# A change to a kernel

A Trainium2 kernel in raw Bass. Each change is traced through the code before it is run; then its result is given, and at the end why.

## The inputs

From the reference program:

~~~python
D_MODEL = 1024
BATCH = 1
SEQ = 256
DEPTH = 1
CHUNK = 64
Q_BLOCK = 128
SB_HEAD_DIM = 64
SB_HEADS = D_MODEL // 128
SB_WIDTH = SB_HEADS * SB_HEAD_DIM
SSM_WIDTH = D_MODEL // 2
SSM_GROUP = 16
SSM_GROUPS = SSM_WIDTH // SSM_GROUP
SSM_STATE = 64
N_MEM = 256
XA_HEADS = 4
XA_HEAD_DIM = D_MODEL // XA_HEADS
D_FF = 11 * D_MODEL // 4
CONV_WIDTH = 3
RMS_EPS = 1e-6
IN_WIDTH = 3 * SB_WIDTH + SSM_WIDTH + 2 * D_MODEL
D_MIX = D_MODEL
D_MLSTM = D_MIX // 2
N_MLSTM_HEADS = 4
DH_MLSTM = D_MLSTM // N_MLSTM_HEADS
CONV_W = 4
D_GMLP = D_MIX - D_MLSTM
N_GMLP_GROUPS = 8
DG_GMLP = D_GMLP // N_GMLP_GROUPS
GMLP_BLOCK = 128
D_IN = 4 * D_MLSTM + 2 * N_MLSTM_HEADS + 2 * D_GMLP
N_EXPERT_GROUPS = 4
EXPERTS_PER_GROUP = 8
N_EXPERTS = N_EXPERT_GROUPS * EXPERTS_PER_GROUP
TOP_K = 2
D_FF_EXPERT = 512
MOE_BLOCK = 128
EPS = 1e-6
_drawn_inputs = setup_inputs
def setup_inputs(seed=0):
    out = dict(first_inputs(seed))
    for name, value in second_inputs(seed + 1).items():
        if name != "x":
            out[name + "_2"] = value
    return out
def setup_inputs(seed=0):
    import zlib
    import numpy as np
    out = dict(_drawn_inputs(seed))
    spreads = {}
    factors = {'b_gate': 7.304,
     'ssm_a_re': 8.0,
     'ssm_b_re': 3.189,
     'ssm_b_im': 3.04,
     'ssm_c_re': 2.862,
     'ssm_c_im': 2.847,
     'ssm_b_glu': 6.614,
     'ffn_conv_b': 4.994,
     'norm1_g_2': 3.528,
     'b_igate_2': 8.0,
     'g_mlstm_out_2': 4.148,
     'g_gmlp_v_2': 8.0,
     'b_spatial_2': 8.0,
     'g_gmlp_out_2': 6.251,
     'norm2_g_2': 4.044,
     'b_router_group_2': 8.0,
     'b_router_expert_2': 4.932,
     'final_g_2': 2.917}
    for name, (base, spread) in spreads.items():
        noise = np.random.default_rng([zlib.crc32(name.encode()), seed]).standard_normal(out[name].shape)
        drawn = base * np.exp(spread * noise) if base else spread * noise
        out[name] = __import__('jax').numpy.asarray(drawn.astype(out[name].dtype))
    for name, factor in factors.items():
        out[name] = (out[name] * factor).astype(out[name].dtype)
    return out
~~~

## The kernel

This version passes the check below. Parts that the changes do not touch are left out, as marked.

~~~python
from contextlib import ExitStack
import numpy as np
import concourse.bass as bass
from concourse import mybir
ALU = mybir.AluOpType
ACT = mybir.ActivationFunctionType
F32 = mybir.dt.float32
I32 = mybir.dt.int32
F32R = mybir.dt.float32r
AX = mybir.AxisListType
P = 128
D = 1024
T = 256
KT = D // P
TT = T // P
RING = 6
SPLIT_RING = 4
UNIT = 8 * P
# ... lines 19 to 21 left out
STILES = 16
XH = 4
FT = 22
# ... lines 25 to 27 left out
EG = 8
# ... lines 29 to 39 left out
UNITS = []
# ... lines 41 to 46 left out
UNITS += [("xq", i) for i in range(8)] + [("xo", i) for i in range(8)]
for i in range(FT + 2):
    if i < FT:
        UNITS += [("fg", i), ("fv", i)]
    if i >= 2:
        UNITS += [("dn", i - 2)]
UNITS += [("v2", i) for i in range(4)] + [("qk2", i) for i in range(8)] + [("o2", i) for i in range(4)]
UNITS += [("vg", i) for i in range(4)] + [("ug", i) for i in range(4)] + [("out2", i) for i in range(8)]
LEFT = [("xk", i) for i in range(8)] + [("xv", i) for i in range(4)] + [("gate", i) for i in range(16)]
# ... lines 56 to 59 left out
assert not LEFT
# ... lines 61 to 68 stand in the diff
COLS = {}
for name, width in (("mix_pre", 8), ("mix_post", 8), ("xa_pre", 8), ("xa_post", 8), ("mem", 8), ("ffn_pre", 8),
                    ("ffn_post", 8), ("norm1", 8), ("norm2", 8), ("final", 8), ("b_gate", 16), ("d", 4),
                    ("b_glu", 4), ("conv0", 44), ("conv1", 44), ("conv2", 44), ("conv_b", 44), ("qk0", 8),
                    ("qk1", 8), ("qk2", 8), ("qk3", 8), ("g_mlstm", 4), ("g_v", 4), ("g_gmlp", 4)):
    COLS[name] = sum(w for _, w in COLS.values()), width
NCOLS = sum(w for _, w in COLS.values())
NORMS = ["mix_pre", "mem", "mix_post", "xa_pre", "xa_post", "ffn_pre", "ffn_post", "norm1", "norm2", "final"]
# ... lines 77 to 80 left out
    def bank(self, key):
        return self.banks[self.at[key] % len(self.banks)]
    def claim(self, pe, key):
        before = self.at[key] - len(self.banks)
# ... lines 85 to 90 left out
def program(nc, dram, out):
    with ExitStack() as ctx:
# ... lines 93 to 96 left out
        ring_at = nc.sbuf_base + -nc.sbuf_base % 32
        ring = sb("ring", [P, RING, UNIT])
# ... lines 99 to 106 stand in the diff
        tri = sb("tri", [P, P])
        before = sb("before", [P, P])
# ... lines 109 to 120 left out
        arena_at = nc.sbuf_base + -nc.sbuf_base % 32
        arena = sb("arena", [P, 31136])
        bbd = sb("bbd", [P, 2, 4, P])
        def view(start, *shape, parts=P):
            n = int(np.prod(shape))
            v = arena[0:parts, start:start + n]
            if len(shape) == 1:
                return v
            names = "abcd"[:len(shape)]
            sizes = {names[i]: shape[i] for i in range(len(shape))}
# ... lines 131 to 145 stand in the diff
        m1, m2, vr, wr = view(22528, 2, T), view(23040, 2, T), view(23552, 2, T), view(24064, 2, T)
# ... lines 147 to 153 left out
        mem = view(28160, KT, T)
        powers = view(30208, 2, 2, STILES)
        ptmp = view(30272, 6, STILES)
        ssm = view(30368, 24, STILES)
# ... lines 158 to 168 left out
        v2 = view(0, TT, 512)
        qk2 = view(1024, 8, T)
# ... lines 171 to 181 left out
        ug = view(16384, 4, T)
# ... lines 183 to 201 left out
        first = view(2680, EG)
# ... lines 203 to 222 left out
        psum = [ctx.enter_context(nc.psum_tensor(f"psum{i}", [P, 512], F32)) for i in range(8)]
        STAT = psum[7]
        landed = [sem(f"landed{i}") for i in range(RING)]
        landed += [sem(f"landed{i}") for i in range(RING, PAIR)]
        used = sem("used")
        s_x = sem("x_lower_in"), sem("x_upper_in")
        s_mem, s_cols, s_par = sem("mem_in"), sem("vectors_in"), sem("ssm_matrices_in")
# ... lines 230 to 232 left out
        hi_ready, lo_ready = sem("weights_high"), sem("weights_low")
        op32, op_high, op_low = sem("operand_ready"), sem("operand_high"), sem("operand_low")
        squares, sums, scales, spread = sem("squares_ready"), sem("sums_ready"), sem("scales_ready"), sem("spread_ready")
        scaled, rb_ready = sem("post_scaled"), sem("spread_copied")
        h_ready, x_ready = sem("h_ready"), sem("x_ready")
# ... lines 238 to 241 left out
        ssm_args, ssm_trig, ssm_ready = sem("ssm_args"), sem("ssm_trig"), sem("ssm_ready")
# ... lines 243 to 286 left out
        pb = BankRing(psum[0:4], pplan, {who: (s, 0, 1) for who, s in p_freed.items()})
# ... lines 288 to 321 left out
        def _(sp):
# ... lines 323 to 325 left out
            for n in range(RING):
                sp.dma_start(ring[:, n], dram["stream"][n]).then_inc(landed[n], 16)
# ... lines 328 to 334 left out
            with sp.Fori(1, DENSE // RING) as i:
                for s in range(RING):
                    sp.wait_ge(used, RING * i + (s + 1 - RING))
# ... lines 338 to 340 left out
            for s in range(RING, PAIR):
                sp.dma_start(pair_slot[s], stream[DENSE + s]).then_inc(landed[s], 16)
            for s in range(RING):
                sp.wait_ge(used, DENSE - RING + s + 1)
                sp.dma_start(pair_slot[s], stream[DENSE + s]).then_inc(landed[s], 16)
            with sp.Fori(1, PAIRS) as i:
                for s in range(PAIR):
                    sp.wait_ge(used, PAIR * i + (DENSE + s + 1 - PAIR))
# ... lines 349 to 352 left out
            with sp.If(n_rounds > 1):
                with sp.Fori(1, n_rounds) as r:
                    with sp.Fori(0, PAIRS) as i:
                        for s in range(PAIR):
                            sp.wait_ge(used, r * (NE * PER_EXPERT) + PAIR * i + (DENSE + s + 1 - PAIR))
# ... lines 358 to 365 left out
        def _(pool):
# ... lines 367 to 374 left out
            pool.dma_start(mem, dram["memT"]).then_inc(s_mem, 16)
# ... lines 376 to 382 left out
            link(pool.affine_select(out=before[:], in_=ones[:], compare_op=ALU.is_gt, fill=0.0, base=0,
# ... lines 384 to 394 left out
                                    base=-64, pattern=[[0, 1]], channel_multiplier=1))
# ... lines 396 to 408 stand in the diff
            for g in range(2):
# ... lines 410 to 412 left out
            pool.dma_start(b_if, dram["b_if"]).then_inc(s_par2, 16)
# ... lines 414 to 420 stand in the diff
            def link(ins):
# ... lines 422 to 434 stand in the diff
                    unit_used(unit(i))
                    act.activation(two(sq, i), pb.bank((key, i))[:], ACT.Square).then_inc(squares, 1)
                def gained(i):
                    for c in range(2):
                        ins = act.mul(post[:, 2 * i + c], pb.bank((key, i))[:, c * T:c * T + T],
                                      col(NORMS[norm], 2 * i + c))
# ... lines 441 to 448 left out
                weights_high(UNIT_AT[unit(3)] + 1 + SPLIT_RING)
                act.wait_ge(spread, norm + 1)
                act.copy(rb[:], STAT[:, T:2 * T]).then_inc(rb_ready, 1)
            def evict(key, unit, dst, scale=None):
                unit_used(unit)
                if scale is None:
                    act.copy(dst, pb.bank(key)[:]).then_inc(p_freed["act"], 1)
                else:
                    act.mul(dst, pb.bank(key)[:], scale).then_inc(p_freed["act"], 1)
                weights_high(UNIT_AT[unit] + 1 + SPLIT_RING)
# ... lines 459 to 461 left out
            def weights_high(end):
# ... lines 463 to 471 stand in the diff
                act.wait_ge(used, UNIT_AT[key] + 1)
            highs = [0]
            def operand_high(dst, src, n_):
                for k in range(n_):
                    highs[0] += 1
                    act.wait_ge(op32, highs[0])
# ... lines 478 to 497 stand in the diff
                evict(("q", i), ("q", 2 * i + 1), two(qT, i), HD ** -0.5)
# ... lines 499 to 502 left out
            def evict_xv(half):
                for tt in range(TT):
                    evict(("xv", 2 * half + tt), ("xv", 4 * half + 3), xv[:, tt, half * 512:half * 512 + 512])
            def filler(slot):
                for name, unit in FILLERS[slot]:
                    i = unit // 2
                    if name == "xk" and unit == 0:
                        act.wait_ge(ssm_ready, 2)
                    if name == "xk" and unit % 2:
# ... lines 512 to 523 left out
            for r in range(HEADS + 1):
# ... lines 525 to 532 left out
                if r:
                    act.wait_ge(*xb.read(("cum", r - 1)))
                    act.activation(w1, w1, ACT.Exp).then_inc(w_exp, 1)
                if r < HEADS:
                    filler(2 * r + 1)
                if r:
# ... lines 539 to 541 left out
                    act.copy(oT[lo:lo + HD, hd // 2], xb.bank(("pv", hd))[lo:lo + HD, 0:T]).then_inc(x_freed["act"], 1)
            act.wait_ge(y_freed, 4)
            act.activation(gt, yT, ACT.Square).then_inc(gelu_sq, 1)
# ... lines 545 to 547 left out
            act.wait_ge(*pb.read(("gate", 7)))
# ... lines 549 to 557 left out
            for i in range(4):
                act.wait_ge(merged_ready, i + 1)
                act.copy(two(hh, i), two(merged, i)).then_inc(merged_high, 1)
# ... lines 561 to 570 left out
            for i in range(8 + 1):
# ... lines 572 to 580 left out
                if i:
# ... lines 582 to 588 left out
                    if tt:
                        act.wait_ge(xo_done, head + 1)
                        act.copy(two(yh, head), pb.bank(("xav", head))[:]).then_inc(xo_high, 1)
# ... lines 592 to 594 left out
            for j in range(FT):
# ... lines 596 to 607 left out
                act.activation(fs[:, b, 0], acc[:, b, 0], ACT.Square).then_inc(gelu_sq, 1)
# ... lines 609 to 621 left out
            act.activation(ifr[:, 7], ifr[:, 7], ACT.Exp).then_inc(em_ready, 1)
# ... lines 623 to 636 left out
            def gelu2(g, key, unit, keep, scratch):
                unit_used(unit)
                act.copy(keep, pb.bank(key)[:])
                act.activation(scratch, pb.bank(key)[:], ACT.Square).then_inc(p_freed["act"], 1)
                act.wait_ge(gelu_in, g + 1)
                act.activation(scratch, scratch, ACT.Tanh, scale=GELU_K * GELU_C).then_inc(gelu_th, 1)
            for i in range(2):
                unit_used(("o2", 2 * i + 1))
                act.activation(two(so, i), pb.bank(("o2", i))[:], ACT.Tanh, scale=0.5).then_inc(p_freed["act"], 1)
                weights_high(UNIT_AT[("o2", 2 * i + 1)] + 1 + SPLIT_RING)
            for i in range(MH):
                act.wait_ge(dec_in, i + 1)
                act.activation(decay, decay, ACT.Exp, scale=-1.0).then_inc(dec_exp, 1)
                if i:
                    act.wait_ge(hm_ready, i)
                act.copy(emb, xb.bank(("rows", i))[:, T:2 * T]).then_inc(x_freed["act"], 1)
                weights_high(UNIT_AT[("vg", 0)] + 2 * i + 2 + SPLIT_RING)
                if i == 1:
                    for tt in range(TT):
                        gelu2(FT + 1 + tt, ("vg", tt), ("vg", 3), gv[:, tt], gvs[:, tt])
                if i == 2:
                    for tt in range(TT):
                        act.wait_ge(vb_ready, tt + 1)
                        act.activation(gvs[:, tt], gv[:, tt], ACT.Square, accum_out=vsum[:, tt:tt + 1]).then_inc(vsq, 1)
                    act.wait_ge(vsq, TT)
                if i >= 2:
                    gelu2(FT + 1 + i, ("ug", i - 2), ("ug", 2 * i - 3), two(ug, i - 2), two(ugs, i - 2))
            act.wait_ge(hm_ready, MH)
            act.activation(sq[:, 0:4], hm, ACT.Square).then_inc(hsq, 1)
            act.wait_ge(gm_ready, 1)
            act.activation(sq[:, 4:8], gm, ACT.Square).then_inc(hsq, 1)
            act.wait_ge(hsum, 1)
            operand_high(yh, h, KT)
            act.wait_ge(sums, 8)
            for i in range(4):
                weights_high(UNIT_AT[("out2", 2 * i + 1)] + 1 + SPLIT_RING)
                act.wait_ge(x_ready, 12 + i + 1)
                act.activation(two(sq, i), two(x, i), ACT.Square).then_inc(squares, 1)
            for i in range(4):
                act.wait_ge(tr_done, i + 1)
                act.copy(xtok[:, i // 2, (i % 2) * 512:(i % 2) * 512 + 512], xb.bank(("tr", i))[:]
                         ).then_inc(x_freed["act"], 1)
            act.wait_ge(rt_max, 1)
            for tt in range(TT):
                act.activation(rsm[:, tt, 8:12], lg[:, tt, 0:NG], ACT.Exp, bias=rsm[:, tt, 0:1],
                               accum_out=rsm[:, tt, 1:2]).then_inc(rt_exp, 1)
            act.wait_ge(rt_max, 2)
            act.activation(rsm[:, :, 4], rsm[:, :, 3], ACT.Exp).then_inc(rt_exp, 1)
# ... lines 685 to 688 left out
            act.copy(xg0, psum[6][:]).then_inc(xg_low, 1)
            with act.Fori(0, n_pairs) as it:
                act.wait_ge(used, it * PAIR + (DENSE + 2 * KT))
# ... lines 692 to 694 left out
                act.copy(xg0, psum[6][:]).then_inc(xg_low, 1)
                act.wait_ge(hT_done, it + 1)
                act.copy(hT.rearrange("p f c -> p (f c)"), psum[4][:]).then_inc(hT_ready, 1)
                act.wait_ge(used, it * PAIR + (DENSE + PAIR))
                act.copy(yg[:, 0:512], psum[6][:]).then_inc(yg_low, 1)
            square_input(9, x, 16)
        @block.vector
        def _(dve):
# ... lines 703 to 713 left out
            def tt_(o, a, b, op):
                return dve.tensor_tensor(o, a, b, op)
# ... lines 716 to 733 left out
            def norm_scale(norm):
                dve.wait_ge(sums, norm + 1)
                link(ts(ms[:, 0:TT], STAT[:, 0:TT], -0.5 / D, ALU.mult, -0.5 * EPS, ALU.add))
                rsqrt(TT).then_inc(scales, 1)
            def normed(norm, src, dst, done):
                dve.wait_ge(spread, norm + 1)
                for k in range(KT):
                    stt(dst[:, k], src[:, k], col(NORMS[norm], k), STAT[:, T:2 * T], ALU.mult, ALU.mult
                        ).then_inc(done, 1)
            def add_normed(norm, key):
                dve.wait_ge(rb_ready, norm // 2)
# ... lines 745 to 755 left out
            def operand_lows(dst_high, dst_low, src, made, n_, done):
                for k in range(n_ + 2):
                    if k < n_:
                        made(k).then_inc(op32, 1)
                    if k >= 2:
                        lows[0] += 1
                        dve.wait_ge(op_high, lows[0])
                        tt_(dst_low[:, k - 2], src[:, k - 2], dst_high[:, k - 2].bitcast(F32), ALU.subtract
                            ).then_inc(done, 1)
            def normed_split(norm, high=hh, low=hl):
                dve.wait_ge(spread, norm + 1)
# ... lines 767 to 775 stand in the diff
            rad, turns, ang, cang, sin, cos = ssm[:, 6], ssm[:, 7], ssm[:, 8], ssm[:, 9], ssm[:, 10], ssm[:, 11]
            lr, li, den, num = ssm[:, 12], ssm[:, 13], ssm[:, 15], ssm[:, 16]
            t1, t2, fre, fim = ssm[:, 17], ssm[:, 18], ssm[:, 19], ssm[:, 20]
            dve.wait_ge(ssm_trig, 1)
# ... lines 780 to 785 left out
            link(ts(ang, ang, 3.1415925, ALU.min, -3.1415925, ALU.max))
# ... lines 787 to 794 stand in the diff
            link(ts(num, lr, -1.0, ALU.add))
# ... lines 796 to 805 left out
            link(tt_(t1, t1, t2, ALU.subtract))
# ... lines 807 to 812 left out
            while w < T:
# ... lines 814 to 819 left out
                link(tt_(rot[:, 0, :, w:2 * w], a3, b3, ALU.subtract))
# ... lines 821 to 823 left out
                if 2 * w < T:
                    tt_(ptmp[:, 0], c_, c_, ALU.mult)
                    tt_(ptmp[:, 1], s_, s_, ALU.mult)
# ... lines 827 to 832 stand in the diff
            fr, fi = (v.unsqueeze(2).to_broadcast([P, STILES, 16]) for v in (fre, fim))
# ... lines 834 to 837 left out
            for g in range(2):
                link(tt_(cbd[64 * g:64 * g + 64, 0, :, 16 * g:16 * g + 16], a3[64 * g:64 * g + 64],
                         b3[64 * g:64 * g + 64], ALU.subtract))
            tt_(a3, craw[:, 0], fi, ALU.mult)
            link(tt_(b3, craw[:, 1], fr, ALU.mult))
            for g in range(2):
                stt(cbd[64 * g:64 * g + 64, 1, :, 16 * g:16 * g + 16], a3[64 * g:64 * g + 64], -1.0,
                    b3[64 * g:64 * g + 64], ALU.mult, ALU.subtract).then_inc(ssm_ready, 1)
# ... lines 846 to 867 left out
            def y_out(i):
                dve.wait_ge(y_done, 4 * i + 4)
                stt(yT[:, i], uT[:, i], col("d", i), STAT[:, 0:T], ALU.mult, ALU.add).then_inc(y_freed, 1)
# ... lines 871 to 902 left out
            dve.wait_ge(*pb.read(("glu", 1)))
            link(ts(gt, gt, 0.5, ALU.mult, 0.5, ALU.add))
            tt_(gt, gt, yT, ALU.mult).then_inc(ossm_ready, 1)
            def merged_rest(i):
                dve.wait_ge(merged_high, i + 1)
                tt_(two(hl, i), two(merged, i), two(hh, i).bitcast(F32), ALU.subtract).then_inc(merged_low, 1)
            for i in range(4):
                for c, key in enumerate(("ba", "bs")):
# ... lines 911 to 924 stand in the diff
                    ).then_inc(p_freed["dve"], 1)
            for i in range(8 + 1):
# ... lines 927 to 930 left out
                if i:
                    dve.wait_ge(*xb.read(("sc", i - 1)))
# ... lines 933 to 948 stand in the diff
                        ins = stt(acc[:, b, c], up[:, b, c, 4 - lag:4 - lag + T], col(f"conv{tap}", FT * c + j),
                                  acc[:, b, c], ALU.mult, ALU.add)
# ... lines 951 to 959 stand in the diff
                    dve.wait_ge(used, UNIT_AT[("dn", j - 3)] + 1)
# ... lines 961 to 974 stand in the diff
            dve.wait_ge(*xb.read(("if", 0)))
            dve.wait_ge(if_ln, 1)
            link(stt(ifr[:, 3], ifr[:, 1], 0.0, ifr[:, 2], ALU.min, ALU.subtract))
            link(dve.tensor_tensor_scan(ifr[:, 4], ifr[:, 9], ifr[:, 3], 0.0, ALU.mult, ALU.add))
            link(tt_(ifr[:, 5], ifr[:, 0], ifr[:, 4], ALU.subtract))
            link(dve.tensor_tensor_scan(ifr[:, 6], ifr[:, 5], ifr[:, 5], 0.0, ALU.max, ALU.max))
            link(tt_(ifr[:, 7], ifr[:, 4], ifr[:, 6], ALU.add))
            ts(ifr[:, 7], ifr[:, 7], -1.0, ALU.mult, 87.0, ALU.min).then_inc(if_rows, 1)
# ... lines 983 to 991 stand in the diff
                                  qs[:, b, c], ALU.mult, ALU.add)
# ... lines 993 to 998 stand in the diff
                stt(scratch, scratch, 1.0 / GELU_C, keep, ALU.add, ALU.mult).then_inc(gelu_in, 1)
# ... lines 1000 to 1002 left out
            def branch_gelu(i):
                if i == 1:
                    for tt in range(TT):
                        dve.wait_ge(*pb.read(("vg", tt)))
                        gelu2(FT + 1 + tt, gv[:, tt], gvs[:, tt]).then_inc(vb_ready, 1)
# ... lines 1008 to 1013 left out
                        ts(gv[:, tt], gv[:, tt], rstd[:, tt:tt + 1], ALU.mult).then_inc(vb_ready, 1)
# ... lines 1015 to 1021 stand in the diff
                dve.wait_ge(rows_done, i + 1)
                bank = xb.bank(("rows", i))
                ts(decay[:, 0:T], bank[:, 0:T], gT[:, 0, i:i + 1], ALU.subtract, 0.0, ALU.max)
# ... lines 1025 to 1030 stand in the diff
                stt(st2, xb.bank(("s2", i))[:, 0:384], c2, decay, ALU.mult, ALU.mult).then_inc(x_freed["dve"], 1)
# ... lines 1032 to 1042 left out
                tt_(hm[:, i], hden, so[:, i], ALU.mult).then_inc(hm_ready, 1)
# ... lines 1044 to 1049 stand in the diff
                    t_ = 2 * i + c
# ... lines 1051 to 1055 left out
            tt_(gm, gm, ug, ALU.mult).then_inc(gm_ready, 1)
# ... lines 1057 to 1062 left out
            def headed(t_):
                i, c = t_ // 2, t_ % 2
                if c == 0:
                    dve.wait_ge(hspread, i + 1)
# ... lines 1067 to 1072 stand in the diff
            dve.memset(zero, 0.0).then_inc(y_zeroed, 1)
# ... lines 1074 to 1076 left out
            for i in range(4):
                dve.wait_ge(used, UNIT_AT[("out2", 2 * i + 1)] + 1)
                if i == 0:
                    dve.wait_ge(x_ready, done_x[0])
                tt_(two(x, i), two(x, i), pb.bank(("out2", i))[:], ALU.add).then_inc(x_ready, 1)
            norm_scale(8)
            normed(8, x, h, h_ready)
# ... lines 1084 to 1109 left out
            tt_(r_[3], r_[12], r_[7], ALU.subtract).then_inc(rt_max, 1)
# ... lines 1111 to 1152 left out
            with dve.Fori(0, n_pairs) as it:
# ... lines 1154 to 1169 left out
                dve.wait_ge(used, it * PAIR + (DENSE + PAIR))
# ... lines 1171 to 1174 left out
            norm_scale(9)
            dve.wait_ge(x_ready, 20)
            normed(9, x, res, res_ready)
        @block.tensor
        def _(pe):
            def unit(key):
                k = UNIT_AT[key]
                pe.wait_ge(landed[k % RING], 16 * (k // RING + 1))
                return ring[:, k % RING]
            def mm(o, a, b, start, stop):
                return pe.matmul(o, a, b, start=start, stop=stop, skip_group_check=True)
# ... lines 1186 to 1202 stand in the diff
            def norm_sums(norm, first=0, beside=None):
                for i in range(first, 4):
                    norm_sum(norm, i)
                if beside is not None:
                    beside()
                pe.wait_ge(scales, norm + 1)
                for tt in range(TT):
                    ins = mm(STAT[:, T + tt * P:T + tt * P + P], rstd[:, tt:tt + 1].to_broadcast([P, P]), ident[:],
                             True, True)
                ins.then_inc(spread, 1)
            def tile_column(bank, key, i, c, src, ready, base):
                w = unit((key, 2 * i + c))
                for k in range(KT):
                    if ready is not None and i == 0 and c == 0:
                        pe.wait_ge(ready, base + k + 1)
                    ins = mm(bank[:, c * T:c * T + T], w[:, k * P:k * P + P], src[:, k], k == 0, k == KT - 1)
                ins.then_inc(used, 1)
            def rows_part(banks, key, first_unit, n_units, src, total, k0):
                for u in range(n_units):
# ... lines 1222 to 1227 left out
                    ins.then_inc(used, 1)
            def split_tile_column(bank, key, i, c, src, ready, base):
                w_high, w_low = split_unit((key, 2 * i + c))
                for k in range(KT):
                    if ready is not None and i == 0 and c == 0:
                        pe.wait_ge(ready, base + k + 1)
                    tile = slice(k * P, k * P + P)
                    ins = mm_split(bank[:, c * T:c * T + T], (w_high[:, tile], w_low[:, tile]),
                                   (src[0][:, k], src[1][:, k]), k == 0, k == KT - 1)
                ins.then_inc(used, 1)
# ... lines 1238 to 1240 left out
            def split_rows(key, src, first, end):
# ... lines 1242 to 1244 left out
                for u in range(first, end):
                    w_high, w_low = split_unit((key, u))
                    for kk in range(2):
                        k = 2 * u + kk
                        for tt in range(TT):
                            tile, columns = slice(tt * P, tt * P + P), slice(kk * 512, kk * 512 + 512)
                            ins = mm_split(pb.bank((key, tt))[:], (src[0][:, k, tile], src[1][:, k, tile]),
                                           (w_high[:, columns], w_low[:, columns]), k == 0, k == KT - 1)
                    ins.then_inc(used, 1)
            def pairs(key, n, src, ready=None, base=0, norm=None):
                for i in range(n):
                    pb.claim(pe, (key, i))
                    split_cols_pair(pb.bank((key, i)), key, i, src, ready, base)
                    if norm is not None and i:
                        norm_sum(norm, i - 1)
# ... lines 1260 to 1268 stand in the diff
                    for tt in range(TT):
                        pb.claim(pe, ("xv", 2 * half + tt))
                rows_part([pb.bank(("xv", 2 * half + tt)) for tt in range(TT)], "xv", 4 * half + first, end - first,
                          mem, KT, 2 * first)
            def filler(slot):
                for name, unit in FILLERS[slot]:
                    i, c = unit // 2, unit % 2
                    if name == "xv":
# ... lines 1277 to 1279 left out
                        pb.claim(pe, (name, i))
# ... lines 1281 to 1287 stand in the diff
                    pe.wait_ge(s_par, 16 * 17)
# ... lines 1289 to 1336 left out
            def half_depth(bank, key, i, src):
# ... lines 1338 to 1342 left out
                ins.then_inc(used, 1)
# ... lines 1344 to 1365 left out
                split_tile_column(pb.bank(("xq", pair)), "xq", pair, c, (hh, hl), h_ready, 16)
            query_unit(0)
            query_unit(1)
            for i in range(8 + 1):
                if i < 8:
                    pe.wait_ge(*pb.read(("xq", i // 2)))
# ... lines 1372 to 1402 left out
            for j in range(FT + 2):
                if j < FT:
                    xb.claim(pe, ("up", j))
                    for c, key in enumerate(("fg", "fv")):
                        w_high, w_low = split_unit((key, j))
                        for k in range(KT):
                            if j == 0 and c == 0:
                                pe.wait_ge(h_ready, 24 + k + 1)
# ... lines 1411 to 1413 left out
                        ins.then_inc(used, 1)
                if j >= 2:
                    w_high, w_low = split_unit(("dn", j - 2))
# ... lines 1417 to 1423 left out
                    ins.then_inc(used, 1)
# ... lines 1425 to 1428 left out
            for c in range(2):
                for k in range(KT):
                    if c == 0:
                        pe.wait_ge(h_ready, 32 + k + 1)
# ... lines 1433 to 1513 left out
            pe.wait_ge(h_ready, 48)
# ... lines 1515 to 1538 left out
            mm(o[:, 2 * NE:3 * NE], ones[:], selm[:, 1], False, True).then_inc(rank_done, 1)
# ... lines 1540 to 1553 left out
            def pair_unit(it, n):
                pe.wait_ge(landed[n], it * 16 + 16 * (DENSE // RING + 1 if n < RING else 1))
# ... lines 1556 to 1561 left out
            with pe.Fori(0, n_pairs) as it:
# ... lines 1563 to 1566 left out
                for k in range(KT):
                    w = [pair_unit(it, 2 * k + e) for e in range(2)]
                    for c in range(2):
                        for e in range(2):
                            ins = mm(psum[4 + c][half[e]], xg[:, k, half[e]], w[e][:, c * FE:c * FE + FE],
                                     k == 0, k == KT - 1)
                            if c:
                                ins.then_inc(used, 1)
# ... lines 1575 to 1590 left out
                for f in range(FE // P):
                    w = [pair_unit(it, 2 * KT + 2 * f + e) for e in range(2)]
                    for c in range(2):
                        for e in range(2):
                            ins = mm(psum[6 + c][half[e]], hT[:, f, half[e]], w[e][:, c * 512:c * 512 + 512],
                                     f == 0, f == FE // P - 1)
                            if c:
                                ins.then_inc(used, 1)
# ... lines 1599 to 1617 left out
        "xk": tiles_of(a["xa_wk"][0]), "xv": row_tiles_of(a["xa_wv"][0]), "xq": tiles_of(a["xa_wq"][0]),
        "xo": tiles_of(a["xa_wo"][0]), "glu": half_tiles_of(a["ssm_w_glu"][0]),
        "ba": half_tiles_of(a["w_branch_attn"][0]), "bs": half_tiles_of(a["w_branch_ssm"][0]),
        "out": tiles_of(a["w_out"][0]), "fg": tiles_of(a["ffn_w_up"][0][:, :FT * P]),
        "fv": tiles_of(a["ffn_w_up"][0][:, FT * P:]), "dn": a["ffn_w_down"][0].reshape(FT, P, D),
        "qk2": tiles_of(win2[:, 0:1024]), "v2": row_tiles_of(win2[:, 1024:1536]), "o2": tiles_of(win2[:, 1536:2048]),
        "ug": tiles_of(win2[:, 2056:2568]), "vg": row_tiles_of(win2[:, 2568:3080]), "out2": tiles_of(a["w_out_2"][0]),
    }
    stream = np.empty((DENSE + NE * PER_EXPERT, P, UNIT), np.float32)
    for n, (key, i) in enumerate(UNITS):
# ... lines 1628 to 1677 left out
~~~

## The check

Each version is built for the chip and then run in the instruction-level simulator with its race detector on. The run must end, and the outputs must be finite and agree with the reference within bounds. A version can fail by a data race, a semaphore race, a deadlock, NaN or inf, wrong values, a read of memory that it has not written, or a refusal by the build. The simulator fills memory that was never written with NaN and refuses most reads of bytes that still belong to an earlier tile. The race detector takes semaphore waits and drains, with what follows from them, as order. Queue order serves between TensorE's matmuls and transposes, except in the row-tile case below; on another engine it does not order a compute instruction's write after an earlier compute instruction's read, whatever the distance. It also counts as data races, when nothing orders them, two engines on one PSUM bank and 32-partition quadrant, reads included; two matmuls from different row tiles of one tiling mode into one bank and quadrant; and two Pool instructions in which different Q7 cores both read or both write the same 16 partitions, the cores being counted from each operand's start partition. A wait on an engine's compute instruction covers its earlier compute instructions. Most reads of SBUF or PSUM bytes last written under another tensor's name are refused, padding included.

## Change 1, to the kernel above

~~~diff
--- before.py
+++ after.py
@@ -61,8 +61,16 @@
 QUERIES_AT = {0: (2, 3), 1: (4,), 2: (5,), 3: (6,), 4: (7,)}
 UNIT_AT = {key: n for n, key in enumerate(UNITS)}
 DENSE = len(UNITS)
-SPLITS = [key for key in UNITS if key[0] not in ("xk", "xv", "glu", "ba", "bs")]
+SPLITS = [key for key in UNITS if key[0] not in ("xk", "xv", "gate", "glu", "ba", "bs")]
 SPLIT_AT = {key: m for m, key in enumerate(SPLITS)}
+EARLY_SPLITS = SPLIT_AT["v", 3] + 1
+LATE_RING = 6
+def high_slot(m):
+    return m % SPLIT_RING if m < EARLY_SPLITS else (m - EARLY_SPLITS) % LATE_RING
+def high_freed(m):
+    if m < EARLY_SPLITS:
+        return m - SPLIT_RING if m >= SPLIT_RING else None
+    return max(m - LATE_RING, EARLY_SPLITS - 1)
 PER_EXPERT = 12
 PAIR = 2 * PER_EXPERT
 assert DENSE % RING == 0
@@ -99,8 +107,8 @@
         parts_at = nc.sbuf_base + -nc.sbuf_base % 32
         parts = sb("parts", [P, SPLIT_RING * UNIT + KT * T])
         x = sb("x", [P, KT, T])
-        h_at = nc.sbuf_base + -nc.sbuf_base % 32
         h = sb("h", [P, KT, T])
+        sq_at = nc.sbuf_base + -nc.sbuf_base % 32
         sq = sb("sq", [P, KT, T])
         ident = sb("ident", [P, P])
         ones = sb("ones", [P, P])
@@ -131,15 +139,16 @@
             return v.rearrange(f"p ({' '.join(names)}) -> p {' '.join(names)}", **sizes)
         def rounded(name, start, shape, base=None):
             return nc.alloc_sbuf_tensor_at(name, shape, F32R, offset=(base or arena_at) + 4 * start)
-        h0h, h0l = rounded("h0_high", SPLIT_RING * UNIT, [P, KT, T], parts_at), rounded("h0_low", 0, [P, KT, T], h_at)
+        h0h, h0l = rounded("h0_high", SPLIT_RING * UNIT, [P, KT, T], parts_at), rounded("h0_low", 0, [P, KT, T], sq_at)
         hh, hl = rounded("h_high", 8192, [P, KT, T]), rounded("h_low", 10240, [P, KT, T])
         yh, yl = rounded("y_high", 12288, [P, KT, T]), rounded("y_low", 14336, [P, KT, T])
-        wh = rounded("w_high", 0, [P, SPLIT_RING, UNIT], parts_at)
+        wh = rounded("w_high", 0, [P, LATE_RING, UNIT], parts_at)
         wl = rounded("w_low", 0, [P, RING, UNIT], ring_at)
         rot = view(0, 2, STILES, T)
         uT, qT, kT = view(8192, 4, T), view(9216, 4, T), view(10240, 4, T)
         v1 = view(11264, TT, 512)
         gates = view(12288, 16, T)
+        msq = view(12288, KT, T)
         xkT, xv = view(16384, KT, T), view(18432, TT, D)
         oT = view(20480, 4, T)
         yT = view(21504, 4, T)
@@ -396,13 +405,6 @@
             link(pool.memset(cbd[:], 0.0))
             pool.iota(slots[:], pattern=[[1, CAP]], base=0, channel_multiplier=0,
                       allow_small_or_imprecise_dtypes=True).then_inc(consts, 1)
-            def weights_low(first, end):
-                for m in range(first, end):
-                    n_ = UNIT_AT[SPLITS[m]]
-                    pool.wait_ge(hi_ready, m + 1)
-                    pool.tensor_tensor(wl[:, n_ % RING], ring[:, n_ % RING],
-                                       wh[:, m % SPLIT_RING].bitcast(F32), ALU.subtract).then_inc(lo_ready, 1)
-            weights_low(0, SPLIT_AT[("v2", 0)])
             pool.wait_ge(used, UNIT_AT["dn", FT - 1] + 1)
             pool.wait_ge(x_ready, 12)
             pool.dma_start(mixw, dram["mixw"]).then_inc(s_par2, 16)
@@ -414,7 +416,6 @@
             pool.dma_start(w_r, dram["w_r"]).then_inc(s_par3, 16)
             pool.dma_start(b_r, bass.AP(tensor=dram["b_r"].tensor, offset=0, ap=[[0, P], [1, 36]])
                            ).then_inc(s_par3, 16)
-            weights_low(SPLIT_AT[("v2", 0)], len(SPLITS))
         @block.scalar
         def _(act):
             n = [0]
@@ -422,13 +423,13 @@
                 n[0] += 1
                 ins.then_inc(act_chain, 1)
                 act.wait_ge(act_chain, n[0])
-            def square_input(norm, src, ready=None):
+            def square_input(norm, src, ready=None, dst=sq):
                 if norm:
                     act.wait_ge(sums, norm)
                 for i in range(4):
                     if ready is not None:
                         act.wait_ge(x_ready, ready + i + 1)
-                    act.activation(sq[:, 2 * i:2 * i + 2], src[:, 2 * i:2 * i + 2], ACT.Square).then_inc(squares, 1)
+                    act.activation(dst[:, 2 * i:2 * i + 2], src[:, 2 * i:2 * i + 2], ACT.Square).then_inc(squares, 1)
             def square_banks(norm, key, unit):
                 act.wait_ge(sums, norm)
                 def squares_of(i):
@@ -463,9 +464,9 @@
                 while split[0] < len(SPLITS) and UNIT_AT[SPLITS[split[0]]] < end:
                     m, n_ = split[0], UNIT_AT[SPLITS[split[0]]]
                     act.wait_ge(landed[n_ % RING], 16 * (n_ // RING + 1))
-                    if m >= SPLIT_RING:
-                        act.wait_ge(used, UNIT_AT[SPLITS[m - SPLIT_RING]] + 1)
-                    act.copy(wh[:, m % SPLIT_RING], ring[:, n_ % RING]).then_inc(hi_ready, 1)
+                    if high_freed(m) is not None:
+                        act.wait_ge(used, UNIT_AT[SPLITS[high_freed(m)]] + 1)
+                    act.copy(wh[:, high_slot(m)], ring[:, n_ % RING]).then_inc(hi_ready, 1)
                     split[0] += 1
             def unit_used(key):
                 weights_high(UNIT_AT[key] + SPLIT_RING)
@@ -478,20 +479,20 @@
                     act.copy(dst[:, k], src[:, k]).then_inc(op_high, 1)
             act.dma_start(cols[:], dram["cols"]).then_inc(s_cols, 16)
             act.dma_start(ssm[:, 0:3], dram["ssm_a"]).then_inc(s_cols, 16)
+            act.wait_ge(s_cols, 32)
+            act.activation(ssm[:, 3], ssm[:, 2], ACT.Exp).then_inc(ssm_trig, 1)
             for i in range(4):
                 act.wait_ge(s_x[i // 2], 16)
                 act.activation(sq[:, 2 * i:2 * i + 2], x[:, 2 * i:2 * i + 2], ACT.Square).then_inc(squares, 1)
-            act.wait_ge(s_cols, 32)
-            act.activation(ssm[:, 3], ssm[:, 2], ACT.Exp).then_inc(ssm_trig, 1)
-            weights_high(SPLIT_RING)
-            operand_high(h0h, h, KT)
-            act.wait_ge(s_mem, 16)
-            square_input(1, mem)
             act.wait_ge(ssm_args, 1)
             act.activation(ssm[:, 6], ssm[:, 4], ACT.Exp).then_inc(ssm_trig, 1)
             act.wait_ge(ssm_args, 2)
             act.activation(ssm[:, 10], ssm[:, 8], ACT.Sin).then_inc(ssm_trig, 1)
             act.activation(ssm[:, 11], ssm[:, 9], ACT.Sin).then_inc(ssm_trig, 1)
+            weights_high(SPLIT_RING)
+            operand_high(h0h, h, KT)
+            act.wait_ge(s_mem, 16)
+            square_input(1, mem, dst=msq)
             for i in range(2):
                 evict(("u", i), ("u", 2 * i + 1), two(uT, i))
             for i in range(2):
@@ -767,9 +768,16 @@
                 operand_lows(high, low, h, lambda k: stt(h[:, k], x[:, k], col(NORMS[norm], k), STAT[:, T:2 * T],
                                                       ALU.mult, ALU.mult), KT, h_ready)
             done_x = [0]
-            norm_scale(0)
+            low = [0]
+            def weights_low(key, i):
+                while low[0] <= SPLIT_AT[key, i]:
+                    m = low[0]
+                    n_ = UNIT_AT[SPLITS[m]]
+                    dve.wait_ge(hi_ready, m + 1)
+                    tt_(wl[:, n_ % RING], ring[:, n_ % RING], wh[:, high_slot(m)].bitcast(F32), ALU.subtract
+                        ).then_inc(lo_ready, 1)
+                    low[0] += 1
             dve.wait_ge(s_cols, 32)
-            normed_split(0, h0h, h0l)
             ts(hb[:, 0:16], cols[:, COLS["b_gate"][0]:COLS["b_gate"][0] + 16], 0.5, ALU.mult)
             ts(hb[:, 16:20], cols[:, COLS["b_glu"][0]:COLS["b_glu"][0] + 4], 0.5, ALU.mult).then_inc(dve_halves, 1)
             are, aim, dt, adt, th = ssm[:, 0], ssm[:, 1], ssm[:, 3], ssm[:, 4], ssm[:, 5]
@@ -787,8 +795,9 @@
             link(ts(t1, ang, -1.0, ALU.mult))
             link(tt_(t1, t1, ang, ALU.max))
             ts(cang, t1, -1.0, ALU.mult, np.pi / 2, ALU.add).then_inc(ssm_args, 1)
-            norm_scale(1)
-            normed(1, mem, mem, h_ready)
+            norm_scale(0)
+            normed_split(0, h0h, h0l)
+            weights_low("u", 3)
             dve.wait_ge(ssm_trig, 4)
             link(tt_(lr, rad, cos, ALU.mult))
             link(tt_(li, rad, sin, ALU.mult))
@@ -827,6 +836,15 @@
                     link(tt_(ptmp[:, 2], c_, s_, ALU.mult))
                     tt_(powers[:, (k + 1) % 2, 0], ptmp[:, 0], ptmp[:, 1], ALU.subtract)
                     link(ts(powers[:, (k + 1) % 2, 1], ptmp[:, 2], 2.0, ALU.mult))
+                if k < 4:
+                    weights_low("q", k)
+                elif k == 4:
+                    norm_scale(1)
+                elif k == 5:
+                    weights_low("k", 3)
+                    normed(1, mem, mem, h_ready)
+                elif k == 6:
+                    weights_low("v", 3)
                 k, w = k + 1, 2 * w
             dve.wait_ge(s_par, 16 * 17)
             dve.wait_ge(consts, 2)
@@ -911,14 +929,19 @@
                     dve.wait_ge(used, UNIT_AT[(key, i)] + 1)
                     if i and c == 0:
                         merged_rest(i - 1)
+                        if i >= 2:
+                            weights_low("out", i - 2)
                     tt_(mg[:, c], two(gates, 4 * c + i), pb.bank((key, i))[:], ALU.mult).then_inc(p_freed["dve"], 1)
                     dve.wait_ge(*pb.read((key, i)))
                 tt_(two(merged, i), mg[:, 0], mg[:, 1], ALU.add).then_inc(merged_ready, 1)
             merged_rest(3)
+            weights_low("out", 7)
             norm_scale(2)
             add_normed(2, "out")
             norm_scale(3)
+            weights_low("xq", 0)
             normed_split(3)
+            weights_low("xq", 3)
             def attended(hh_):
                 dve.wait_ge(xo_high, hh_ + 1)
                 tt_(two(yl, hh_), pb.bank(("xav", hh_))[:], two(yh, hh_).bitcast(F32), ALU.subtract
@@ -933,16 +956,25 @@
                     link(dve.reciprocal(sm[:, 3, i - 1:i], sm[:, 1, i - 1:i]))
                     ts(prob[:, (i - 1) % 2], prob[:, (i - 1) % 2], sm[:, 3, i - 1:i], ALU.mult
                        ).then_inc(prob_ready, 1)
+                if i < 4:
+                    weights_low("xq", 4 + i)
+                elif i >= 6:
+                    weights_low("xo", i - 6)
                 if i >= 3 and i % 2:
                     attended(i // 2 - 1)
             attended(XH - 1)
+            weights_low("xo", 7)
             norm_scale(4)
             add_normed(4, "xo")
             norm_scale(5)
+            weights_low("fg", 0)
             normed_split(5)
+            weights_low("fg", 1)
             link(dve.memset(up[:, :, :, 0:4], 0.0))
             for j in range(FT):
                 b = j % 3
+                if j + 1 < FT:
+                    weights_low("fv", j + 1)
                 dve.wait_ge(*xb.read(("up", j)))
                 for tap, lag in ((1, 1), (0, 2)):
                     for c in range(2):
@@ -951,9 +983,13 @@
                     if tap:
                         link(ins)
                 ins.then_inc(conv_g, 1)
+                if j >= 1:
+                    weights_low("dn", j - 1)
                 dve.wait_ge(conv_g, j + 1)
                 dve.wait_ge(gelu_sq, j + 2)
                 stt(fs[:, b, 0], fs[:, b, 0], 1.0 / GELU_C, acc[:, b, 0], ALU.add, ALU.mult).then_inc(gelu_in, 1)
+                if j + 2 < FT:
+                    weights_low("fg", j + 2)
                 dve.wait_ge(gelu_th, j + 2)
                 link(stt(fs[:, b, 1], fs[:, b, 0], 1.0, acc[:, b, 0], ALU.add, ALU.mult))
                 if j >= 3:
@@ -961,14 +997,18 @@
                 link(stt(hid32[:, b], fs[:, b, 1], 0.5, acc[:, b, 1], ALU.mult, ALU.mult))
                 link(dve.tensor_copy(yh[:, b], hid32[:, b]))
                 tt_(yl[:, b], hid32[:, b], yh[:, b].bitcast(F32), ALU.subtract).then_inc(hid_ready, 1)
+            weights_low("dn", FT - 1)
             norm_scale(6)
+            weights_low("v2", 1)
             add_normed(6, "dn")
+            weights_low("v2", 3)
             norm_scale(7)
             normed_split(7)
             dve.wait_ge(s_par2, 16 * 5)
             dve.wait_ge(if_done, 1)
             bank = xb.bank(("if", 0))
             ts(ifr[:, 1], bank[0:MH, T:2 * T], b_if[:, 1:2], ALU.add).then_inc(if_ready, 1)
+            weights_low("qk2", 0)
             link(ts(ifr[:, 0], bank[0:MH, 0:T], b_if[:, 0:1], ALU.add))
             link(dve.memset(ifr[:, 9], 1.0))
             tt_(mixw, mixw, mask_le[:, 0].unsqueeze(1).to_broadcast([P, GG, P]), ALU.mult).then_inc(x_freed["dve"], 1)
@@ -983,9 +1023,14 @@
             link(dve.memset(qraw[:, :, :, 0:4], 0.0))
             dve.wait_ge(if_rows, 1)
             dve.nop().then_inc(qpad, 1)
+            weights_low("qk2", 2)
             for i in range(4):
                 b = i % 2
+                if i < 3:
+                    weights_low("qk2", 2 * i + 3)
                 dve.wait_ge(*pb.read(("qk2", i)))
+                if i < 3:
+                    weights_low("qk2", min(2 * i + 4, 7))
                 for tap in (2, 1, 0):
                     for c in range(2):
                         ins = stt(qs[:, b, c], qraw[:, b, c, 1 + tap:1 + tap + T], col(f"qk{tap}", 2 * i + c),
@@ -993,6 +1038,8 @@
                     if tap:
                         link(ins)
                 ins.then_inc(qk_conv, 1)
+                if i == 3:
+                    weights_low("o2", 1)
                 dve.wait_ge(qk_th, i + 1)
                 stt(qk2[:, 2 * i:2 * i + 2], qt[:, b], 1.0, qs[:, b], ALU.add, ALU.mult).then_inc(qk_ready, 1)
             def gelu2(g, keep, scratch):
@@ -1015,7 +1062,9 @@
                 if i >= 2:
                     dve.wait_ge(*pb.read(("ug", i - 2)))
                     link(gelu2(FT + 1 + i, two(ug, i - 2), two(ugs, i - 2)))
+            weights_low("o2", 3)
             dve.wait_ge(*pb.read(("o2", 1)))
+            weights_low("vg", 0)
             link(ts(so, so, 0.5, ALU.mult, 0.5, ALU.add))
             c2 = 0.25 * P ** -0.5
             def decay_in(i):
@@ -1025,6 +1074,9 @@
                 ts(decay[:, T:384], bank[:, P:T], gT[:, 1, i:i + 1], ALU.subtract, 0.0, ALU.max).then_inc(dec_in, 1)
             decay_in(0)
             for i in range(MH):
+                weights_low("vg", 1 if i == 0 else 3)
+                if i >= 2:
+                    weights_low("ug", 2 * i - 3)
                 dve.wait_ge(dec_exp, i + 1)
                 link(tt_(decay, decay, mask_le[:].rearrange("p a t -> p (a t)"), ALU.mult))
                 dve.wait_ge(s2_done, i + 1)
@@ -1044,6 +1096,7 @@
                 dve.wait_ge(hm_ready, i + 1)
                 branch_gelu(i)
             for i in range(2):
+                weights_low("out2", 2 * i + 1)
                 dve.wait_ge(mix_done, i + 1)
                 bank = xb.bank(("mix", i))
                 for c in range(2):
@@ -1067,6 +1120,7 @@
                 src, g_ = (hm[:, t_], col("g_mlstm", t_)) if t_ < 4 else (gm[:, t_ - 4], col("g_gmlp", t_ - 4))
                 return stt(h[:, t_], src, g_, xb.bank(("hspread", i))[:, c * T:c * T + T], ALU.mult, ALU.mult)
             operand_lows(yh, yl, h, headed, KT, op_low)
+            weights_low("out2", 7)
             link(ts(first, slots[:, 0:EG], -1.0, ALU.mult, float(EG), ALU.add))
             link(dve.memset(rank, -1.0))
             link(dve.memset(wall, 0.0))
@@ -1186,17 +1240,18 @@
             def split_unit(key):
                 m = SPLIT_AT[key]
                 pe.wait_ge(lo_ready, m + 1)
-                return wh[:, m % SPLIT_RING], wl[:, UNIT_AT[key] % RING]
+                return wh[:, high_slot(m)], wl[:, UNIT_AT[key] % RING]
             def mm_split(o, a_parts, b_parts, start, stop):
                 (ah, al), (bh, bl) = a_parts, b_parts
                 mm(o, ah, bh, start, False)
                 mm(o, ah, bl, False, False)
                 return mm(o, al, bh, False, stop)
             def norm_sum(norm, i):
+                src = msq if norm == 1 else sq
                 pe.wait_ge(squares, 4 * norm + i + 1)
                 for k in range(2 * i, 2 * i + 2):
                     for tt in range(TT):
-                        ins = mm(STAT[:, tt:tt + 1], sq[:, k, tt * P:tt * P + P], ones[:, 0:1],
+                        ins = mm(STAT[:, tt:tt + 1], src[:, k, tt * P:tt * P + P], ones[:, 0:1],
                                  k == 0 and tt == 0, k == KT - 1)
                 if i == 3:
                     ins.then_inc(sums, 1)
@@ -1260,9 +1315,8 @@
             pe.wait_ge(consts, 1)
             norm_sums(0)
             pairs("u", 2, (h0h, h0l), h_ready, 0)
-            norm_sums(1)
             pairs("q", 2, (h0h, h0l))
-            pairs("k", 2, (h0h, h0l))
+            norm_sums(1, 0, lambda: pairs("k", 2, (h0h, h0l)))
             split_rows("v", (h0h, h0l), 0, 4)
             def xv_units(half, first, end):
                 if first == 0:
@@ -1281,7 +1335,7 @@
                     if name == "xk":
                         tile_column(pb.bank(("xk", i)), "xk", i, c, mem, h_ready, 8)
                     else:
-                        split_tile_column(pb.bank(("gate", i)), "gate", i, c, (h0h, h0l), None, 0)
+                        tile_column(pb.bank(("gate", i)), "gate", i, c, h, None, 0)
             def inputs_of(j):
                 i, q = j // 4, j % 4
                 if j == 0:
~~~

### Trace

1. Hunks in order.
- SPLITS drops "gate"; `EARLY_SPLITS`, `LATE_RING = 6`, `high_slot` and `high_freed` are new.
- `h0l` moves from `h`'s bytes to `sq`'s; `wh` grows to 6 slots over `parts`; `msq` is a view at arena 12288.
- Pool loses both `weights_low` runs (waits on `hi_ready`, increments of `lo_ready`).
- ACT: `square_input` gains `dst`; `weights_high` uses the new slot functions; the SSM activations move ahead of `weights_high(SPLIT_RING)` and `operand_high`; norm 1 squares go to `msq`.
- DVE: a new `weights_low(key, i)`; norms 0 and 1 move; calls are spread from "u" to "out2".
- PE: `split_unit` uses `high_slot`; `norm_sum` reads `msq` for norm 1; norm 1 goes after "q" with "k" beside it; "gate" uses `tile_column` on `h`.

2. Does a six-slot `wh` fit, and does it clobber `h0h`? `parts` is 4*1024 + 2048 = 6144 elements, exactly 6*1024. Slots 4 and 5 are `h0h`'s bytes. A late `m` waits for `used` of `SPLITS[max(m - 6, EARLY_SPLITS - 1)]`, never earlier than v 3, and "gate" no longer reads `h0h`. The second tenant of a late slot waits for the tenant six before. `high_freed` closes this.

3. Is `sq` free when `h0l` is written? DVE runs `norm_scale(0)` first, whose `dve.wait_ge(sums, norm + 1)` follows PE's last norm 0 read. ACT's next `sq` write is in `square_banks`, behind `unit_used(unit(i))` on "out" units, after the last `h0l` read in "v". Each reader sees bytes written under its own name. `h` itself now keeps fp32, which the gate matmul reads; the `h_ready` increments sit on later DVE instructions than the `h` writes, so PE's earlier `h_ready` waits cover it.

4. Is `msq` (12288 to 14336) disturbed? `v1` ends at 12288. `gates` is written only after gate matmuls, queued on PE behind `norm_sums(1...)`. The rotation scratch views are in left-out lines, so they are not guessed at.

5. Start, by values. ACT raises `ssm_trig` 1, does the four norm 0 squares, then waits for `ssm_args` 1 and 2, which DVE gives before `norm_scale(0)`. ACT then copies splits 0 to 3 and serves `op32`. DVE makes the lows for u0 to u3. For q0 (m = 4) ACT needs `used` of u0, which PE can run. At k = 4, `norm_scale(1)` needs `sums` 2; PE gives it after "q" and before "k". At k = 5 the "k" highs need only "q" used, and `normed` waits for `spread` 2, which PE gives after "k". No cycle here.

6. Removed Pool block: waits on `hi_ready` leave with it, but the `mixw` DMA that follows keeps its own `used` and `x_ready` 12 waits. The subtraction is a two-input SBUF `tensor_tensor`, legal on DVE.

7. Because DVE is one in-order stream, each `weights_low` stops all later DVE work until ACT has made that high part. So each site asks: can ACT reach that high without later DVE work? For "fg" 1, `square_banks` ends with `weights_high(UNIT_AT[unit(3)] + 1 + SPLIT_RING)`, four units ahead, before its wait on `spread`. That suffices for "fg" 1. For the merge loop, the FFN loop and "v2", parts of ACT's side are left out, so those sites stay undecided.

8. Decay loop, with vg0 = V: vg is V..V+3, ug V+4..V+7, out2 V+8..V+15. ACT's turn i ends highs below `V + 2*i + 2 + 4`: V+6, V+8, V+10, V+12. DVE's i = 2 wants ug1 = V+5 and i = 3 wants ug3 = V+7; both exist in time. Next, `weights_low("out2", 2 * i + 1)` wants V+9 then V+11; ACT's i = 3 gives all below V+12. These pass.

9. Now `weights_low("out2", 7)`, right after `operand_lows(yh, yl, h, headed, KT, op_low)`. It wants highs through V+15. After the decay loop, which has reached V+11, ACT does the two `hsq` squares, waits for `hsum`, runs `operand_high(yh, h, KT)` (eight copies, no `weights_high`), and waits for `sums` 8. Then come the lines
`weights_high(UNIT_AT[("out2", 2 * i + 1)] + 1 + SPLIT_RING)`
`act.wait_ge(x_ready, 12 + i + 1)`.
For i = 0 the end is V+9+1+4 = V+14, and the loop test is `UNIT_AT[...] < end`, so the last high is V+13, out2 5. ACT then waits for `x_ready` 13. Highs of out2 6 and 7 come only on i = 1, with end V+16.

10. Who gives `x_ready` 13? The DVE loop `tt_(two(x, i), two(x, i), pb.bank(("out2", i))[:], ALU.add).then_inc(x_ready, 1)`, which stands after `weights_low("out2", 7)` in DVE's order. Could another increment supply it? The first add waits for `done_x[0]`; Pool takes 12 as the count after the FFN; the final norm waits for 20, which leaves no spare increment.

11. Could a left-out ACT line have made out2 6 earlier? Its high waits for `landed` of unit V+14, and SP refills that ring slot only after unit V+8 (out2 0) is used. PE's out2 0 needs the yh/yl operand, and ACT itself makes yh in the printed stretch before this loop. An earlier attempt would hang on its own. No line escapes the order.

12. The cycle is closed: DVE waits in `dve.wait_ge(hi_ready, m + 1)` for out2 6; ACT waits for `x_ready` 13; that increment is behind DVE's wait. PE can finish out2 0 to 5, but `used` frees neither engine. Formerly Pool did this wait, and DVE went on to its adds.

13. Ranking: the aliasing and the early reordering close in printed lines, and no certain fault precedes this one. The cycle over out2 6 occurs on every schedule. The forecast is a deadlock.

Verdict before the run: it deadlocks (chance of passing: 4 in 100).

### Result

The version deadlocked.

~~~text
DeadlockException: Deadlock detected!
simulate(): machine quiescent with 31 timeline(s) still parked — deadlock:
  core 0 I-175: parked on SemWait { wait: SyncWait { sync_type: semaphore, id: 124, ant_name: Some("used"), wait_mode: sem_ge_imm, wait_value: Some(177), wait_reg: None }, receive_overhead_ns: 0 }
  core 0 I-1854: parked on SemWait { wait: SyncWait { sync_type: semaphore, id: 146, ant_name: Some("x_ready"), wait_mode: sem_ge_imm, wait_value: Some(13), wait_reg: None }, receive_overhead_ns: 8 }
  core 0 I-3896: parked on SemWait { wait: SyncWait { sync_type: semaphore, id: 134, ant_name: Some("weights_high"), wait_mode: sem_ge_imm, wait_value: Some(137), wait_reg: None }, receive_overhead_ns: 7 }
[cut]
~~~

## Trying a fix

Steps 9, 10 and 12 found this fault. `weights_high` 137 is out2 6 (`m` = 136), where DVE stands; ACT stands at `x_ready` 13. The message is cut. A repair must raise 13 before asking for out2 6; splitting the DVE call keeps ACT's order.

~~~diff
--- before.py
+++ after.py
@@ -1121,5 +1121,5 @@
                 return stt(h[:, t_], src, g_, xb.bank(("hspread", i))[:, c * T:c * T + T], ALU.mult, ALU.mult)
             operand_lows(yh, yl, h, headed, KT, op_low)
-            weights_low("out2", 7)
+            weights_low("out2", 5)
             link(ts(first, slots[:, 0:EG], -1.0, ALU.mult, float(EG), ALU.add))
             link(dve.memset(rank, -1.0))
@@ -1134,4 +1134,6 @@
                     dve.wait_ge(x_ready, done_x[0])
                 tt_(two(x, i), two(x, i), pb.bank(("out2", i))[:], ALU.add).then_inc(x_ready, 1)
+                if i == 0:
+                    weights_low("out2", 7)
             norm_scale(8)
             normed(8, x, h, h_ready)
~~~

ACT makes highs through out2 5 before waiting for `x_ready` 13, so the first call returns. The add at i = 0 needs only out2 0 and 1 and raises 13. ACT then squares and, at i = 1, makes highs 6 and 7 before asking for 14; their ring and `wh` slots are free once out2 0 and 1 are used. All 138 lows are still made. A later fault in left-out expert code or an unreported race remains the main risk. Chance of passing: 86 in 100.

The patched version passed the check.

The pass confirms that out2 6 and 7 can be made after the first add; the patched version was not run on a chip. The patch cures the cycle and gives up only making those two lows before that add. The call could also stand after the add at i = 1. "The add at i = 0 needs only out2 0 and 1" is too narrow: it also waits for `done_x[0]`. "A repair must raise 13 before asking for out2 6" is too strict: by the printed lines ACT could instead make the highs of out2 6 and 7 before its wait for 13, since their ring and `wh` slots need only out2 0 and 1 used. The run tested both hunks together.

## Why change 1 failed

The deciding rule comes from code and message: an engine's in-order stream stops at its wait, so no increment behind that wait can be the one that releases it. Before the change Pool made the lows, and its wait did not hold up the add into `x` that raises `x_ready` to 13. The Trainium skill's hang guide, "Debugging Trainium Hangs", names unsatisfiable semaphore waits as a usual cause, so a chip would hang too (not run).

The trace in hindsight. Steps 9, 10 and 12 decided it. One side remark is likely false. Step 12: "PE can finish out2 0 to 5". The message leaves a `used` wait at 177 unmet. If it is SP's `DENSE - RING + s + 1`, with DENSE a multiple of 6, then DENSE is 180 and s is 2. In that case `used` stayed below 177, so PE finished at most out2 0 to 3, likely held in `norm_sum` by missing squares. The out2 call is left out, so this is not pinned. Step 4 on the rotation scratch and step 7 on the merge loop, FFN loop and "v2" left points open that rest on left-out lines. The failing run went past those step 7 sites, and the patched version passed with all of them in place.

To carry over. When work that waits for a producer is moved into another engine's in-order stream, check for each place where it waits that the producer can make the last input it wants before any wait on something that comes later in that stream.
